# A change to a kernel

A Trainium2 kernel in Tile. Each change is traced through the code before it is run; then its result is given, and at the end why.

## The inputs

From the reference program:

~~~python
D_MODEL = 2048
BATCH = 1
SEQ = 256
DEPTH = 1
N_MEM = 256
D_MIX = 2 * D_MODEL
D_SSD = D_MIX // 2
D_SC = D_MIX - D_SSD
SSD_HEADDIM = 64
SSD_HEADS = D_SSD // SSD_HEADDIM
SSD_GROUPS = 4
SSD_STATE = 128
SSD_CONV = 4
SSD_CHUNK = 256
D_XBC = D_SSD + 2 * SSD_GROUPS * SSD_STATE
DT_MIN = 1e-3
DT_MAX = 1e-1
SC_CONV = 3
SC_GROUPS = 16
XA_HEADS = 4
XA_HEADDIM = 128
D_XA = XA_HEADS * XA_HEADDIM
D_FF = ((8 * D_MODEL + 3 * 256 - 1) // (3 * 256)) * 256
NORM_EPS = 1e-5
D_IN_PROJ = D_SSD + D_XBC + SSD_HEADS + 3 * D_SC
IN_SPLITS = [D_SSD,
             D_SSD + D_XBC,
             D_SSD + D_XBC + SSD_HEADS,
             D_SSD + D_XBC + SSD_HEADS + D_SC,
             D_SSD + D_XBC + SSD_HEADS + 2 * D_SC]
CHUNK = 64
Q_BLOCK = 128
HEAD_DIM = 64
N_HEADS_DIFF = D_MODEL // (4 * HEAD_DIM)
N_HEADS_SB = D_MODEL // (4 * HEAD_DIM)
N_HEADS_CH = D_MODEL // (4 * HEAD_DIM)
DIFF_WIDTH = N_HEADS_DIFF * 2 * HEAD_DIM
SB_WIDTH = N_HEADS_SB * HEAD_DIM
def setup_inputs(seed=0):
    out = dict(first_inputs(seed))
    for name, value in second_inputs(seed + 1).items():
        if name != "x":
            out[name + "_2"] = value
    return out
def setup_inputs(seed=0):
    import zlib
    import numpy as np
    out = dict(_drawn_inputs(seed))
    spreads = {}
    factors = {'d_skip': 6.176,
     'ssd_norm': 3.839,
     'sc_norm': 4.28,
     'mem_norm': 8.0,
     'norm_xa': 8.0,
     'norm_ffn': 4.111,
     'lambda_q2_2': 8.0,
     'lambda_k2_2': 7.822,
     'diff_subln_2': 2.747,
     'sb_norm_2': 2.841,
     'ch_norm_2': 2.889,
     'conv_b_2': 7.018,
     'lambda_q1_2': 64.0,
     'lambda_k1_2': 8.0,
     'ffn_norm_2': 3.43}
    for name, (base, spread) in spreads.items():
        noise = np.random.default_rng([zlib.crc32(name.encode()), seed]).standard_normal(out[name].shape)
        drawn = base * np.exp(spread * noise) if base else spread * noise
        out[name] = jnp.asarray(drawn.astype(out[name].dtype))
    for name, factor in factors.items():
        out[name] = (out[name] * factor).astype(out[name].dtype)
    return out
~~~

## The kernel

This version passes the check below.

~~~python
import math
from contextlib import ExitStack
import numpy as np
import concourse.bass as bass
import concourse.tile as tile
from concourse import mybir
from concourse._compat import with_exitstack
F32 = mybir.dt.float32
F32R = mybir.dt.float32r
I32 = mybir.dt.int32
AF = mybir.ActivationFunctionType
ALU = mybir.AluOpType
AX = mybir.AxisListType
P = 128
T = 256
D = 2048
NB = D // P
DFF = 5632
NFB = DFF // P
NXBC = 3072 // P
HEADS = 32
EPS = 1e-5
EPS2 = 1e-6
MASKED = -1e30
_PCOLS = [
    ("norm_mix", 16), ("norm_xa", 16), ("norm_ffn", 16), ("norm_final", 16), ("mem_norm", 16),
    ("attn_norm_2", 16), ("ffn_norm_2", 16), ("final_norm_2", 16),
    ("ssd_conv_w", 4 * NXBC), ("ssd_conv_b", NXBC), ("ssd_norm", 16), ("sc_norm", 16),
    ("sc_conv_w", 3 * 16), ("conv_w_2", 3 * NFB), ("conv_b_2", NFB),
    ("diff_subln_2", 1), ("sb_norm_2", 4), ("ch_norm_2", 4),
    ("dt_bias", HEADS), ("a_log", HEADS), ("d_skip", HEADS),
    ("lambda_q1_2", 64), ("lambda_k1_2", 64), ("lambda_q2_2", 64), ("lambda_k2_2", 64),
]
_POFF = {}
_n = 0
for _k, _w in _PCOLS:
    _POFF[_k] = _n
    _n += _w
NPAR = _n
NGAIN = 128
_CCOLS = [("ident", 128), ("triu", 128), ("ones", 128), ("triu2", 128), ("step", 128)]
_LCOLS = [("strict", 384), ("dist", 384)]
_COFF = {}
_n = 0
for _k, _w in _CCOLS:
    _COFF[_k] = _n
    _n += _w
NCST = _n
_WEIGHTS = {
    "w_in": (D, [(0, 2048, 512), (2048, 5120, 256), (5152, 11296, 256)]),
    "w_out": (2 * D, [(0, D, 256)]),
    "w_q": (D, [(0, 512, 256)]), "w_k": (D, [(0, 512, 256)]), "w_v": (D, [(0, 512, 512)]),
    "w_o": (512, [(0, D, 256)]),
    "w_gate": (D, [(0, DFF, 256)]), "w_up": (D, [(0, DFF, 256)]), "w_down": (DFF, [(0, D, 256)]),
    "w_qkv_2": (D, [(0, 2048, 256), (2048, 3072, 512), (3072, 4096, 256), (4096, 4608, 512),
                    (4608, 5632, 256), (5632, 6144, 512)]),
    "w_o_2": (D, [(0, D, 256)]),
    "w_gate_2": (D, [(0, DFF, 256)]), "w_up_2": (D, [(0, DFF, 256)]), "w_down_2": (DFF, [(0, D, 256)]),
}
def _tile_index(name, r0, c0):
    rows, parts = _WEIGHTS[name]
    n = 0
    for a, b, width in parts:
        per = rows * width // (1024 * P)
        if a <= c0 < b:
            return n + (c0 - a) // width * per + r0 * width // (1024 * P)
        n += (b - a) // width * per
    raise ValueError((name, r0, c0))
@with_exitstack
def block_kernel(ctx: ExitStack, tc: tile.TileContext, g: dict, out: bass.AP, dump=None):
    nc = tc.nc
    V, S, PE = nc.vector, nc.scalar, nc.tensor
    cp = ctx.enter_context(tc.tile_pool(name="cp", bufs=1))
    wp = ctx.enter_context(tc.tile_pool(name="wp", bufs=3))
    big = ctx.enter_context(tc.tile_pool(name="big", bufs=1))
    tp = ctx.enter_context(tc.tile_pool(name="tp", bufs=2))
    mmp = ctx.enter_context(tc.tile_pool(name="mmp", bufs=2, space=bass.MemoryType.PSUM))
    sdp = ctx.enter_context(tc.tile_pool(name="sdp", bufs=4, space=bass.MemoryType.PSUM))
    dr = ctx.enter_context(tc.tile_pool(name="dr", bufs=1, space=bass.MemoryType.DRAM))
    def r32(ap):
        return ap.bitcast(F32)
    def over(ap, n):
        return ap.unsqueeze(1).broadcast_to([ap.shape[0], n, ap.shape[1]])
    ident = cp.tile([P, P], F32, name="ident")
    nc.scalar.dma_start(ident, g["consts"][:, 0:P])
    gains = cp.tile([P, NGAIN], F32, name="gains")
    nc.scalar.dma_start(gains, g["params"][:, 0:NGAIN])
    cst = cp.tile([P, NCST - P], F32, name="cst")
    par = cp.tile([P, NPAR - NGAIN], F32, name="par")
    def C(name):
        o = _COFF[name] - P
        return cst[:, o:o + dict(_CCOLS)[name]]
    def pcol(name, j=0, n=1):
        o = _POFF[name] + j
        return gains[:, o:o + n] if o < NGAIN else par[:, o - NGAIN:o - NGAIN + n]
    ones = C("ones")
    triu1 = cst[:, 0:256]
    cbmask = cst[:, 0:384]
    cnt = [0]
    def nm(s):
        cnt[0] += 1
        return f"{s}_{cnt[0]}"
    def x_tile(tag, bufs):
        return big.tile([P, 4, 512], F32R, name=nm(tag), tag=tag, bufs=bufs)
    def q_tile(shape, name="q"):
        return big.tile(shape, F32, name=nm(name), tag="Q", bufs=8)
    def a_tile(dt=F32R):
        return big.tile([P, 4, 512], dt, name=nm("A"), tag="A", bufs=5)
    def v_tile():
        return big.tile([P, 4, 512], F32R, name=nm("V"), tag="V", bufs=3)
    def tmp(w, tag, bufs=2, dt=F32, parts=P):
        shape = [parts] + (list(w) if isinstance(w, (list, tuple)) else [w])
        return tp.tile(shape, dt, name=nm(tag), tag=tag, bufs=bufs)
    def bank(shape, pool=None, tag="sd"):
        return (pool or sdp).tile(shape, F32, name=nm(tag), tag=tag)
    def rsqrt(v, n):
        i = tmp(n, "rq_i", dt=I32)
        V.tensor_scalar(i, v.bitcast(I32), 1, None, ALU.arith_shift_right)
        V.tensor_scalar(i, i, -1.0, float(0x5F3759DF), ALU.mult, ALU.add)
        y = i.bitcast(F32)
        for it in range(3):
            w = tmp(n, "rq_w")
            V.tensor_tensor(w, y, y, ALU.mult)
            V.scalar_tensor_tensor(w, w, -0.5, v, ALU.mult, ALU.mult)
            y2 = tmp(n, "rq_y", bufs=4)
            V.scalar_tensor_tensor(y2, w, 1.5, y, ALU.add, ALU.mult)
            y = y2
        return y
    def mean_eps(ps, n, width, eps):
        v = tmp(n, "rq_v")
        V.tensor_scalar(v, ps, 1.0 / width, eps, ALU.mult, ALU.add)
        return v
    def tok_sums(sq_list, into, col):
        for h in range(2):
            PE.matmul(into[:, h, col:col + 1], sq_list[:, h * P:(h + 1) * P], ones[:, 0:1],
                      start=True, stop=True)
    def spread(r_tok_cols):
        ps = bank([P, 256])
        for h in range(2):
            dg = tmp(P, "diag")
            V.tensor_scalar(dg, ident, r_tok_cols[h], None, ALU.mult)
            PE.matmul(ps[:, h * P:(h + 1) * P], ones, dg, start=True, stop=True)
        return ps
    side = []
    rate = [1]
    def step():
        while side:
            try:
                next(side[0])
                return
            except StopIteration:
                side.pop(0)
    def tick():
        for _ in range(rate[0]):
            step()
    def flush():
        while side:
            step()
    def split_w(raw, shape):
        wh = wp.tile(shape, F32R, name=nm("wh"), tag="wh", bufs=3)
        wl = wp.tile(shape, F32R, name=nm("wl"), tag="wl", bufs=3)
        S.activation(wh, raw, AF.Copy)
        V.tensor_tensor(wl, raw, r32(wh), ALU.subtract)
        return wh, wl
    def load_w(w, r0, c0, nk, cols):
        raw = wp.tile([P, nk, cols], F32, name=nm("raw"), tag="raw", bufs=4)
        nc.sync.dma_start(raw, g[w][_tile_index(w, r0, c0)].rearrange("p (k n) -> p k n", k=nk))
        return split_w(raw, [P, nk, cols])
    def products(ps, wh, wl, xt, first, last):
        for j in range(2):
            for k in range(4):
                PE.matmul(ps[:, j, :], wh[:, k, j * P:(j + 1) * P], xt[:, k, :], start=first and k == 0, stop=False)
        for j in range(2):
            for k in range(4):
                PE.matmul(ps[:, j, 0:256], wl[:, k, j * P:(j + 1) * P], xt[:, k, 0:256],
                          start=False, stop=last and k == 3)
    def project_f(w, r0, c0, xts):
        ps = mmp.tile([P, 2, 512], F32, name=nm("mm"), tag="mm")
        nk = len(xts)
        for kt, xt in enumerate(xts):
            wh, wl = load_w(w, r0 + 512 * kt, c0, 4, 256)
            products(ps, wh, wl, xt, kt == 0, kt == nk - 1)
            tick()
        return ps
    def project_s(w, r0, c0, xt):
        ps = mmp.tile([P, 2, 256], F32, name=nm("mm"), tag="mm")
        wh, wl = load_w(w, r0, c0, 4, 256)
        for part, (a, o) in enumerate(((wh, 0), (wh, 256), (wl, 0))):
            for j in range(2):
                for k in range(4):
                    PE.matmul(ps[:, j, :], a[:, k, j * P:(j + 1) * P], xt[:, k, o:o + 256],
                              start=part == 0 and j == 0 and k == 0, stop=part == 2 and j == 1 and k == 3)
        tick()
        return ps
    def total(ps):
        t = tmp((2, 256), "t2", 5)
        S.activation(t, ps[:, :, 256:512], AF.Copy)
        V.tensor_tensor(t, ps[:, :, 0:256], t, ALU.add)
        return t
    def project_t(w, r0, c0, xts):
        ps = mmp.tile([P, 2, 512], F32, name=nm("mm"), tag="mm")
        nk = 2 * len(xts)
        for kt in range(nk):
            wh, wl = load_w(w, r0 + 256 * kt, c0, 2, 512)
            xt = xts[kt // 2]
            for t in range(2):
                for kk in range(2):
                    k = 2 * (kt % 2) + kk
                    hi = xt[:, k, t * P:(t + 1) * P]
                    lo = xt[:, k, 256 + t * P:256 + (t + 1) * P]
                    PE.matmul(ps[:, t, :], hi, wh[:, kk, :], start=kt == 0 and kk == 0, stop=False)
                    PE.matmul(ps[:, t, :], lo, wh[:, kk, :], start=False, stop=False)
                    PE.matmul(ps[:, t, :], hi, wl[:, kk, :], start=False, stop=kt == nk - 1 and kk == 1)
            tick()
        return [ps[:, 0, :], ps[:, 1, :]]
    def split_scaled(dst, j, src, gcol):
        S.activation(dst[:, j, 0:256], src, AF.Copy, scale=gcol)
        V.scalar_tensor_tensor(dst[:, j, 256:512], src, gcol, r32(dst[:, j, 0:256]), ALU.mult, ALU.subtract)
    def split_plain(dst, j, n, src):
        S.activation(dst[:, j:j + n, 0:256], src, AF.Copy)
        V.tensor_tensor(dst[:, j:j + n, 256:512], src, r32(dst[:, j:j + n, 0:256]), ALU.subtract)
    class Norm:
        def __init__(self, gain=None):
            self.acc = None
            self.gain = gain
        def add(self, blk, src):
            sq = tmp((2, 256), "t2", 5)
            if self.gain is None:
                S.activation(sq, src, AF.Square)
            else:
                for j in range(2):
                    S.activation(sq[:, j, :], src[:, j, :], AF.Square, scale=pcol(self.gain, blk + j))
            if self.acc is None:
                self.acc = tp.tile([P, 256], F32, name=nm("ssq"), tag="ssq", bufs=2)
                V.tensor_tensor(self.acc, sq[:, 0, :], sq[:, 1, :], ALU.add)
            else:
                V.tensor_tensor(self.acc, self.acc, sq[:, 0, :], ALU.add)
                V.tensor_tensor(self.acc, self.acc, sq[:, 1, :], ALU.add)
        def sums(self):
            ps = bank([P, 2, 1])
            tok_sums(self.acc, ps, 0)
            return ps[:, :, 0]
    def keep_tok(y, name):
        t = tp.tile([P, 2], F32, name=nm(name), tag="rtok", bufs=4)
        V.tensor_copy(t, y)
        return t
    def keep_spread(r_tok, mult=None):
        ps = spread([r_tok[:, h:h + 1] for h in range(2)])
        t = tp.tile([P, 256], F32, name=nm("rB"), tag="rB", bufs=2)
        S.activation(t, ps, AF.Copy)
        return t
    def finish_norm(nrm, eps):
        r = keep_tok(rsqrt(mean_eps(nrm.sums(), 2, D, eps), 2), "rtok")
        return r, keep_spread(r)
    def dbg(name, ap):
        if dump is not None and name in dump:
            nc.sync.dma_start(dump[name], ap)
    def flat(t):
        return t.rearrange("p a b -> p (a b)")
    def norm_heads(ops, nh, eps, gains, dst):
        wd_h = 512 // nh
        ss = tmp((2, nh), "hss")
        for t in range(2):
            sq = tmp((2, 256), "t2", 5)
            S.activation(flat(sq), ops[t], AF.Square)
            V.tensor_reduce(ss[:, t, :], flat(sq).rearrange("p (h d) -> p h d", d=wd_h), AX.X, ALU.add)
            yield
        r = rsqrt(mean_eps(flat(ss), 2 * nh, wd_h, eps), 2 * nh)
        yield
        o = q_tile([P, 2, 512], "o")
        for t in range(2):
            V.tensor_tensor(o[:, t, :].rearrange("p (h d) -> p h d", d=wd_h),
                            ops[t].rearrange("p (h d) -> p h d", d=wd_h),
                            r[:, t * nh:(t + 1) * nh].unsqueeze(2).broadcast_to([P, nh, wd_h]), ALU.mult)
        yield
        for b in range(2):
            ps = bank([P, 2, 256])
            for j in range(2):
                for t in range(2):
                    c = (2 * b + j) * P
                    PE.transpose(ps[:, j, t * P:(t + 1) * P], o[:, t, c:c + P], ident)
            for j in range(2):
                split_scaled(dst, 2 * b + j, ps[:, j, :], gains[2 * b + j])
            yield
    xts = []
    nrm = Norm()
    def next_x(n):
        xin = q_tile([P, 4, 256], "xin")
        for b in range(2):
            s_ = slice(2 * b, 2 * b + 2)
            nc.scalar.dma_start(xin[:, s_, :], g["x"][n][:, s_, :])
        xt = x_tile("X", 4)
        for j in range(4):
            split_scaled(xt, j, xin[:, j, :], pcol("norm_mix", 4 * n + j))
        for b in range(2):
            nrm.add(4 * n + 2 * b, xin[:, 2 * b:2 * b + 2, :])
        xts.append(xt)
    def first_groups(c0):
        pss = [mmp.tile([P, 2, 512], F32, name=nm("mm"), tag="mm") for _ in range(2)]
        for kt in range(4):
            next_x(kt)
            if kt == 1:
                nc.scalar.dma_start(cst, g["consts"][:, P:NCST])
                nc.scalar.dma_start(par, g["params"][:, NGAIN:NPAR])
            for i, ps in enumerate(pss):
                wh, wl = load_w("w_in", 512 * kt, c0 + 256 * i, 4, 256)
                products(ps, wh, wl, xts[kt], kt == 0, kt == 3)
        return pss
    xpad = [cp.tile([P, 2, 259], F32, name=f"xpad{i}") for i in range(2)]
    for t in xpad:
        nc.gpsimd.memset(t[:, :, 0:3], 0.0)
    pad_i = [0]
    def next_pad():
        pad_i[0] += 1
        return xpad[pad_i[0] % 2]
    def conv_silu(c0, blk0, dst, pss=None):
        for b in range(2):
            xp = next_pad()
            ps = pss[b] if pss else project_f("w_in", 0, c0 + 256 * b, xts)
            V.tensor_tensor(xp[:, :, 3:259], total(ps), over(rB, 2), ALU.mult)
            acc = tmp((2, 256), "t2", 5)
            for j in range(2):
                blk = blk0 + 2 * b + j
                tap = [pcol("ssd_conv_w", i * NXBC + blk) for i in range(4)]
                S.activation(acc[:, j, :], xp[:, j, 0:256], AF.Identity, scale=tap[0],
                             bias=pcol("ssd_conv_b", blk))
                for i in range(1, 4):
                    V.scalar_tensor_tensor(acc[:, j, :], xp[:, j, i:i + 256], tap[i], acc[:, j, :],
                                           ALU.mult, ALU.add)
            S.activation(dst[:, 2 * b:2 * b + 2, :], acc, AF.Silu)
    dt = cp.tile([P, 2, 32], F32, name="dt")
    acs_t = cp.tile([P, 2, 32], F32, name="acs_t")
    acs_dram = dr.tile([32, 256], F32, name="acs_dram")
    def time_steps():
        wd = wp.tile([P, 16, 32], F32, name="wd", tag="raw", bufs=4)
        nc.scalar.dma_start(wd, g["w_dt"].rearrange("p (k n) -> p k n", k=16))
        wdh, wdl = split_w(wd, [P, 16, 32])
        dps = bank([P, 512])
        for k in range(16):
            if k % 8 == 7:
                yield
            xt = xts[k // 4]
            PE.matmul(dps[0:32, :], wdh[:, k, :], xt[:, k % 4, :], start=k == 0, stop=False)
            PE.matmul(dps[0:32, 0:256], wdl[:, k, :], xt[:, k % 4, 0:256], start=False, stop=k == 15)
        dpt = tmp((2, 256), "t2", 5)
        S.activation(dpt[0:32, 0, :], dps[0:32, 256:512], AF.Copy)
        V.tensor_tensor(dpt[0:32, 0, :], dps[0:32, 0:256], dpt[0:32, 0, :], ALU.add)
        yield
        dps = bank([P, 2, 32])
        for t in range(2):
            PE.transpose(dps[:, t, :], dpt[0:32, 0, t * P:(t + 1) * P], ident[0:32, 0:32])
        dtw = tp.tile([P, 8, 2, 32], F32, name="dtw", tag="t2", bufs=5)
        z = dtw[:, 0, :, :]
        for t in range(2):
            V.scalar_tensor_tensor(z[:, t, :], dps[:, t, :], r_tok[:, t:t + 1], pcol("dt_bias", 0, HEADS),
                                   ALU.mult, ALU.add)
        yield
        e = dtw[:, 1, :, :]
        S.activation(e, z, AF.Abs)
        S.activation(e, e, AF.Exp, scale=-1.0)
        s = dtw[:, 2, :, :]
        V.tensor_scalar(s, e, 2.0, None, ALU.add)
        V.reciprocal(s, s)
        V.tensor_tensor(s, s, e, ALU.mult)
        yield
        s2 = dtw[:, 3, :, :]
        V.tensor_tensor(s2, s, s, ALU.mult)
        q = dtw[:, 4, :, :]
        V.tensor_scalar(q, s2, 1.0 / 17, None, ALU.mult)
        for c in (15, 13, 11, 9, 7, 5, 3):
            V.scalar_tensor_tensor(q, q, 1.0 / c, s2, ALU.add, ALU.mult)
        V.scalar_tensor_tensor(q, q, 1.0, s, ALU.add, ALU.mult)
        V.tensor_scalar(z, z, 0.0, None, ALU.max)
        V.scalar_tensor_tensor(dt, q, 2.0, z, ALU.mult, ALU.add)
        yield
        ea = tmp(32, "dt_ea", 1)
        S.activation(ea, pcol("a_log", 0, HEADS), AF.Exp)
        dA = dtw[:, 5, :, :]
        V.scalar_tensor_tensor(dA, dt, -1.0, over(ea, 2), ALU.mult, ALU.mult)
        yield
        aps = bank([P, 256])
        PE.matmul(aps[0:32, :], dA[:, 0, :], triu1, start=True, stop=False)
        PE.matmul(aps[0:32, 128:256], dA[:, 1, :], triu1[:, 0:128], start=False, stop=True)
        acs = tmp((2, 256), "t2", 5)[:, 0, :]
        V.tensor_copy(acs[0:32, :], aps[0:32, :])
        nc.scalar.dma_start(acs_dram, acs[0:32, :])
        tps = bank([P, 2, 32])
        PE.matmul(tps[:, 0, :], triu1[:, 0:128], dA[:, 0, :], start=True, stop=True)
        PE.matmul(tps[:, 1, :], ones, dA[:, 0, :], start=True, stop=False)
        PE.matmul(tps[:, 1, :], triu1[:, 0:128], dA[:, 1, :], start=False, stop=True)
        V.tensor_copy(acs_t, tps)
    pss = first_groups(4096)
    r_tok, rB = finish_norm(nrm, EPS)
    side.append(time_steps())
    BC = []
    for i in range(2):
        t = q_tile([P, 4, 256], "BC")
        conv_silu(4096 + 512 * i, 16 + 4 * i, t, None if i else pss)
        BC.append(t)
    Bt, Ct = BC
    zx = []
    for gi in range(4):
        zt = a_tile(F32)
        banks = project_t("w_in", 0, 512 * gi, xts)
        for t in range(2):
            S.activation(zt[:, t, :], banks[t], AF.Silu, scale=r_tok[:, t:t + 1])
        xs = zt.rearrange("p a b -> p (a b)")[:, 1024:2048].rearrange("p (a b) -> p a b", a=4)
        conv_silu(2048 + 512 * gi, 4 * gi, xs)
        zx.append((zt, xs))
    def ssd_group(gi):
        zt, xs = zx[gi]
        cps = bank([P, 384])
        PE.matmul(cps[:, 0:256], Bt[:, gi, 0:128], Ct[:, gi, :], start=True, stop=True)
        PE.matmul(cps[:, 256:384], Bt[:, gi, 128:256], Ct[:, gi, 128:256], start=True, stop=True)
        cb = tmp(384, "w384", 3)
        V.tensor_tensor(cb, cps, cbmask, ALU.mult)
        yield
        xdt = q_tile([P, 2, 512], "xdt")
        xsd = q_tile([P, 2, 512], "xsd")
        for t in range(2):
            ps = bank([P, 512])
            for j in range(4):
                PE.transpose(ps[:, j * P:(j + 1) * P], xs[:, j, t * P:(t + 1) * P], ident)
            p8 = ps.rearrange("p (h d) -> p h d", d=64)
            V.tensor_tensor(xdt[:, t, :].rearrange("p (h d) -> p h d", d=64), p8,
                            dt[:, t, 8 * gi:8 * gi + 8].unsqueeze(2).broadcast_to([P, 8, 64]), ALU.mult)
            V.tensor_tensor(xsd[:, t, :].rearrange("p (h d) -> p h d", d=64), p8,
                            pcol("d_skip", 8 * gi, 8).unsqueeze(2).broadcast_to([P, 8, 64]), ALU.mult)
            yield
        yps = [bank([P, 512]) for _ in range(2)]
        for pr in range(4):
            h0 = 8 * gi + 2 * pr
            row = tmp((2, 256), "t2", 5)
            nc.scalar.dma_start(row, acs_dram[h0:h0 + 2, :].partition_broadcast(P))
            dec = tmp((2, 384), "dec")
            for i in range(2):
                V.tensor_scalar(dec[:, i, 0:256], row[:, i, :], acs_t[:, 0, h0 + i:h0 + i + 1], 0.0,
                                ALU.subtract, ALU.min)
                V.tensor_scalar(dec[:, i, 256:384], row[:, i, 128:256], acs_t[:, 1, h0 + i:h0 + i + 1], 0.0,
                                ALU.subtract, ALU.min)
            S.activation(dec, dec, AF.Exp)
            yield
            V.tensor_tensor(dec, dec, over(cb, 2), ALU.mult)
            for i in range(2):
                c = 64 * (2 * pr + i)
                PE.matmul(yps[0][:, c:c + 64], dec[:, i, 0:128], xdt[:, 0, c:c + 64], start=True, stop=True)
                PE.matmul(yps[1][:, c:c + 64], dec[:, i, 128:256], xdt[:, 0, c:c + 64], start=True, stop=False)
                PE.matmul(yps[1][:, c:c + 64], dec[:, i, 256:384], xdt[:, 1, c:c + 64], start=False, stop=True)
            yield
        ss = tmp(2, "ss")
        for t in range(2):
            V.tensor_tensor(xsd[:, t, :], yps[t], xsd[:, t, :], ALU.add)
            V.tensor_tensor(xsd[:, t, :], xsd[:, t, :], r32(zt[:, t, :]), ALU.mult)
            junk = tmp((2, 256), "t2", 5)
            S.activation(flat(junk), xsd[:, t, :], AF.Square, accum_out=ss[:, t:t + 1])
            yield
        rg = rsqrt(mean_eps(ss, 2, 512, EPS), 2)
        yield
        yt = a_tile()
        for t in range(2):
            V.tensor_scalar(xsd[:, t, :], xsd[:, t, :], rg[:, t:t + 1], None, ALU.mult)
        yield
        for b in range(2):
            ps = bank([P, 2, 256])
            for j in range(2):
                for t in range(2):
                    c = (2 * b + j) * P
                    PE.transpose(ps[:, j, t * P:(t + 1) * P], xsd[:, t, c:c + P], ident)
            for j in range(2):
                split_scaled(yt, 2 * b + j, ps[:, j, :], pcol("ssd_norm", 4 * gi + 2 * b + j))
            yield
        ys.append(yt)
    rB2 = tp.tile([P, 256], F32, name="rB2", tag="t1", bufs=1)
    V.tensor_tensor(rB2, rB, rB, ALU.mult)
    def sc_norm(j, u):
        ops = []
        for t in range(2):
            ps = bank([P, 512])
            for i in range(4):
                PE.transpose(ps[:, i * P:(i + 1) * P], u[:, i, t * P:(t + 1) * P], ident)
            ops.append(ps)
        yield
        vt = a_tile() if j == 3 else v_tile()
        yield from norm_heads(ops, 4, EPS, [pcol("sc_norm", 4 * j + i) for i in range(4)], vt)
        vs.append(vt)
    def sc_group(j):
        cu = q_tile([P, 4, 258], "cu")
        nc.gpsimd.memset(cu[:, :, 0:2], 0.0)
        u = q_tile([P, 4, 256], "u")
        for b in range(2):
            V.tensor_tensor(u[:, 2 * b:2 * b + 2, :], total(project_f("w_in", 0, 5152 + 512 * j + 256 * b, xts)),
                            over(rB2, 2), ALU.mult)
        for b in range(2):
            V.tensor_tensor(cu[:, 2 * b:2 * b + 2, 2:258], total(project_f("w_in", 0, 9248 + 512 * j + 256 * b, xts)),
                            u[:, 2 * b:2 * b + 2, :], ALU.mult)
            for i in (2 * b, 2 * b + 1):
                blk = 4 * j + i
                tap = [pcol("sc_conv_w", t * 16 + blk) for t in range(3)]
                S.activation(u[:, i, :], cu[:, i, 0:256], AF.Copy, scale=tap[0])
                for t in (1, 2):
                    V.scalar_tensor_tensor(u[:, i, :], cu[:, i, t:t + 256], tap[t], u[:, i, :], ALU.mult, ALU.add)
        for b in range(2):
            s_ = slice(2 * b, 2 * b + 2)
            V.tensor_tensor(u[:, s_, :], u[:, s_, :], over(rB, 2), ALU.mult)
            V.tensor_tensor(u[:, s_, :], total(project_f("w_in", 0, 7200 + 512 * j + 256 * b, xts)), u[:, s_, :],
                            ALU.mult)
        side.append(sc_norm(j, u))
    flush()
    ys, vs = [], []
    for j in range(4):
        side.append(ssd_group(j))
        sc_group(j)
    H = []
    for n in range(4):
        ht = q_tile([P, 4, 256], "h")
        nc.sync.dma_start(ht, g["x"][n])
        H.append(ht)
    def add_res(n, w, r0, acts, after=None):
        for b in range(2):
            s_ = slice(2 * b, 2 * b + 2)
            if len(acts) == 1:
                ps = project_s(w, r0, 512 * n + 256 * b, acts[0])
                V.tensor_tensor(H[n][:, s_, :], H[n][:, s_, :], ps, ALU.add)
            else:
                ps = project_f(w, r0, 512 * n + 256 * b, acts)
                for part in range(2):
                    V.tensor_tensor(H[n][:, s_, :], H[n][:, s_, :], ps[:, :, 256 * part:256 * part + 256], ALU.add)
            if after is not None:
                after(n, b, H[n][:, s_, :])
    class NextX:
        def __init__(self, gain, norms):
            self.tiles = []
            self.gain = gain
            self.norms = norms
        def __call__(self, n, b, src):
            if b == 0:
                self.tiles.append(x_tile("X", 4))
            for j in range(2):
                split_scaled(self.tiles[n], 2 * b + j, src[:, j, :], self.gain(4 * n + 2 * b + j))
            for nrm in self.norms:
                nrm.add(4 * n + 2 * b, src)
    mts = []
    mem_r = {}
    def memory():
        nrm_m = Norm()
        for n in range(4):
            src = q_tile([P, 4, 256], "mem")
            nc.scalar.dma_start(src, g["mem"][n])
            yield
            mt = a_tile()
            for b in range(2):
                for j in (2 * b, 2 * b + 1):
                    split_scaled(mt, j, src[:, j, :], pcol("mem_norm", 4 * n + j))
                nrm_m.add(4 * n + 2 * b, src[:, 2 * b:2 * b + 2, :])
                yield
            mts.append(mt)
        mem_r["tok"], mem_r["B"] = finish_norm(nrm_m, EPS)
    while len(ys) < 4:
        step()
    for n in range(4):
        add_res(n, "w_out", 0, ys)
    flush()
    side.append(memory())
    nrm = Norm()
    nx = NextX(lambda j: pcol("norm_xa", j), [nrm])
    xts = nx.tiles
    for n in range(4):
        add_res(n, "w_out", 2048, vs, nx)
    flush()
    rm_tok, rmB = mem_r["tok"], mem_r["B"]
    r_tok, rB = finish_norm(nrm, EPS)
    for n in range(4):
        dbg(f"h1_{n}", H[n])
    kf = q_tile([P, 4, 256], "kf")
    for b in range(2):
        V.tensor_tensor(kf[:, 2 * b:2 * b + 2, :], total(project_f("w_k", 0, 256 * b, mts)), over(rmB, 2),
                        ALU.mult)
    qf = q_tile([P, 4, 256], "qf")
    for b in range(2):
        V.tensor_tensor(qf[:, 2 * b:2 * b + 2, :], total(project_f("w_q", 0, 256 * b, xts)), over(rB, 2),
                        ALU.mult)
    scale = 128.0 ** -0.5
    pTs = []
    def xa_softmax():
        sps, pts = [], []
        for h in range(4):
            ps = bank([P, 2, 256])
            for t in range(2):
                PE.matmul(ps[:, t, :], qf[:, h, t * P:(t + 1) * P], kf[:, h, :], start=True, stop=True)
            sps.append(ps)
        yield
        for ps in sps:
            mx = tmp(2, "mx")
            V.tensor_reduce(mx, ps, AX.X, ALU.max)
            V.tensor_scalar(mx, mx, -scale, None, ALU.mult)
            pt = tmp((2, 256), "t2", 5)
            sm = tmp(2, "sm")
            for t in range(2):
                S.activation(pt[:, t, :], ps[:, t, :], AF.Exp, bias=mx[:, t:t + 1], scale=scale,
                             accum_out=sm[:, t:t + 1])
            V.reciprocal(sm, sm)
            for t in range(2):
                V.tensor_scalar(pt[:, t, :], pt[:, t, :], sm[:, t:t + 1], None, ALU.mult)
            pts.append(pt)
            yield
        for h, pt in enumerate(pts):
            ps = bank([P, 2, 256])
            for m in range(2):
                for t in range(2):
                    PE.transpose(ps[:, m, t * P:(t + 1) * P], pt[:, t, m * P:(m + 1) * P], ident)
            if h % 2 == 0:
                pT2 = q_tile([P, 4, 256], "pT")
            pT = pT2[:, 2 * (h % 2):2 * (h % 2) + 2, :]
            S.activation(pT, ps, AF.Copy)
            pTs.append(pT)
            yield
    rate[0] = 2
    side.append(xa_softmax())
    vm = q_tile([P, 2, 512], "vm")
    banks = project_t("w_v", 0, 0, mts)
    for t in range(2):
        S.activation(vm[:, t, :], banks[t], AF.Copy, scale=rm_tok[:, t:t + 1])
    flush()
    rate[0] = 1
    ot = a_tile()
    for b in range(2):
        ps = bank([P, 2, 256])
        for j in range(2):
            h = 2 * b + j
            for m in range(2):
                PE.matmul(ps[:, j, :], vm[:, m, h * P:(h + 1) * P], pTs[h][:, m, :], start=m == 0, stop=m == 1)
        split_plain(ot, 2 * b, 2, ps)
    nrm = Norm()
    nx = NextX(lambda j: pcol("norm_ffn", j), [nrm])
    xts = nx.tiles
    for n in range(4):
        add_res(n, "w_o", 0, [ot], nx)
    r_tok, rB = finish_norm(nrm, EPS)
    for n in range(4):
        dbg(f"h2_{n}", H[n])
    def feed_forward(wg, wu, wd_, rB, xts, conv, after):
        groups = [[0, 1, 2, 3], [4, 5, 6, 7], [8, 9, 10]]
        for gi, grp in enumerate(groups):
            acts = []
            for f in grp:
                sg = q_tile([P, 4, 256], "sg")
                for b in range(2):
                    s_ = slice(2 * b, 2 * b + 2)
                    gt = total(project_f(wg, 0, 512 * f + 256 * b, xts))
                    if not conv:
                        V.tensor_tensor(gt, gt, over(rB, 2), ALU.mult)
                        S.activation(sg[:, s_, :], gt, AF.Silu)
                        continue
                    xp = next_pad()
                    V.tensor_tensor(xp[:, :, 3:259], gt, over(rB, 2), ALU.mult)
                    gt = tmp((2, 256), "t2", 5)
                    for j in range(2):
                        blk = 4 * f + 2 * b + j
                        tap = [pcol("conv_w_2", i * NFB + blk) for i in range(3)]
                        S.activation(gt[:, j, :], xp[:, j, 1:257], AF.Identity, scale=tap[0],
                                     bias=pcol("conv_b_2", blk))
                        for i in (1, 2):
                            V.scalar_tensor_tensor(gt[:, j, :], xp[:, j, 1 + i:257 + i], tap[i], gt[:, j, :],
                                                   ALU.mult, ALU.add)
                    S.activation(sg[:, s_, :], gt, AF.Silu)
                at = a_tile()
                for b in range(2):
                    s_ = slice(2 * b, 2 * b + 2)
                    V.tensor_tensor(sg[:, s_, :], sg[:, s_, :], over(rB, 2), ALU.mult)
                    V.tensor_tensor(sg[:, s_, :], total(project_f(wu, 0, 512 * f + 256 * b, xts)), sg[:, s_, :],
                                    ALU.mult)
                    split_plain(at, 2 * b, 2, sg[:, s_, :])
                acts.append(at)
            for n in range(4):
                add_res(n, wd_, 2048 * gi, acts, after if gi == 2 else None)
    nrm1, nrm2 = Norm(), Norm("norm_final")
    gg = cp.tile([P, 16], F32, name="gg")
    V.tensor_tensor(gg, pcol("norm_final", 0, 16), pcol("attn_norm_2", 0, 16), ALU.mult)
    nx = NextX(lambda j: gg[:, j:j + 1], [nrm1, nrm2])
    feed_forward("w_gate", "w_up", "w_down", rB, xts, False, nx)
    for n in range(4):
        dbg(f"h3_{n}", H[n])
    r1 = keep_tok(rsqrt(mean_eps(nrm1.sums(), 2, D, EPS), 2), "r1")
    m2 = tmp(2, "m2")
    V.tensor_tensor(m2, nrm2.sums(), r1, ALU.mult)
    V.tensor_tensor(m2, m2, r1, ALU.mult)
    r2 = rsqrt(mean_eps(m2, 2, D, EPS2), 2)
    r_tok = tp.tile([P, 2], F32, name="r12", tag="rtok", bufs=4)
    V.tensor_tensor(r_tok, r1, r2, ALU.mult)
    rB = keep_spread(r_tok)
    r1B = keep_spread(r1)
    xts = nx.tiles
    wqkv = "w_qkv_2"
    lc = q_tile([P, 2, 384], "lc")
    nc.scalar.dma_start(lc, g["masks"])
    strict, dist = lc[:, 0, :], lc[:, 1, :]
    lam = cp.tile([P, 4], F32, name="lam")
    for i in range(2):
        pr = tmp(64, "lamp", 1)
        V.tensor_tensor(pr, pcol(f"lambda_q{i + 1}_2", 0, 64), pcol(f"lambda_k{i + 1}_2", 0, 64), ALU.mult)
        V.tensor_reduce(lam[:, i:i + 1], pr, AX.X, ALU.add)
    S.activation(lam[:, 0:2], lam[:, 0:2], AF.Exp)
    lam_init = 0.8 - 0.6 * math.exp(-0.3 * 0)
    V.scalar_tensor_tensor(lam[:, 2:3], lam[:, 1:2], -lam_init, lam[:, 0:1], ALU.add, ALU.subtract)
    nlam = lam[:, 2:3]
    subg = cp.tile([P, 1], F32, name="subg")
    V.tensor_scalar(subg, pcol("diff_subln_2"), 1.0 - lam_init, None, ALU.mult)
    def qk_group(c0, dst, qscale):
        for b in range(2):
            V.scalar_tensor_tensor(dst[:, 2 * b:2 * b + 2, :], total(project_f(wqkv, 0, c0 + 256 * b, xts)), qscale,
                                   over(rB, 2), ALU.mult, ALU.mult)
    def v_group(c0, dst):
        banks = project_t(wqkv, 0, c0, xts)
        for t in range(2):
            S.activation(dst[:, t, :], banks[t], AF.Copy, scale=r_tok[:, t:t + 1])
    def view(t, o, a, b):
        return flat(t)[:, o:o + a * b].rearrange("p (a b) -> p a b", a=a)
    KH = ((0, 0, 128), (1, 128, 256))
    def probs_T(w, dstw):
        ps = bank([P, 384])
        for i in range(3):
            PE.transpose(ps[:, i * P:(i + 1) * P], w[:, i * P:(i + 1) * P], ident)
        S.activation(dstw, ps, AF.Copy)
    def times_v(ops, c, wT, v, vc, width):
        PE.matmul(ops[0][:, c:c + width], wT[:, 0:128], v[:, 0, vc:vc + width], start=True, stop=True)
        PE.matmul(ops[1][:, c:c + width], wT[:, 128:256], v[:, 0, vc:vc + width], start=True, stop=False)
        PE.matmul(ops[1][:, c:c + width], wT[:, 256:384], v[:, 1, vc:vc + width], start=False, stop=True)
    def softmax_parts(sc, n, sm, mx):
        for t, c, w in KH:
            V.tensor_reduce(mx[:, t, :], sc[:, :, c:c + w], AX.X, ALU.max, negate=True)
            for i in range(n):
                S.activation(sc[:, i, c:c + w], sc[:, i, c:c + w], AF.Exp, bias=mx[:, t, i:i + 1],
                             accum_out=sm[:, t, i:i + 1])
        V.reciprocal(sm, sm)
    def diff_heads(half, vv):
        ops = None
        for hh in range(4):
            h = 4 * half + hh
            sc = tmp((2, 384), "dec")
            for c in range(2):
                rows = slice(64 * c, 64 * c + 64)
                ps = bank([P, 384])
                PE.matmul(ps[:, 0:128], qa8[rows, h, 0:128], ka8[rows, h, 0:128], start=True, stop=True)
                PE.matmul(ps[:, 128:384], qa8[rows, h, 128:256], ka8[rows, h, 0:256], start=True, stop=True)
                V.scalar_tensor_tensor(sc[:, c, :], dist, float(2.0 ** -(h + 1)), ps, ALU.mult, ALU.add)
            yield
            sm, mx = tmp((2, 2), "sm2"), tmp((2, 2), "mx2")
            softmax_parts(sc, 2, sm, mx)
            yield
            wt = tmp(384, "w384", 3)
            for t, c, w in KH:
                V.tensor_scalar(sc[:, 1, c:c + w], sc[:, 1, c:c + w], sm[:, t, 1:2], nlam, ALU.mult, ALU.mult)
                V.scalar_tensor_tensor(wt[:, c:c + w], sc[:, 0, c:c + w], sm[:, t, 0:1], sc[:, 1, c:c + w],
                                       ALU.mult, ALU.add)
            yield
            wT = tmp(384, "w384", 3)
            probs_T(wt, wT)
            yield
            if hh == 0:
                ops = [bank([P, 512]) for _ in range(2)]
            times_v(ops, P * hh, wT, vv, P * hh, P)
            yield
        yt = v_tile()
        yield from norm_heads(ops, 4, EPS, [subg] * 4, yt)
        y2.append(yt)
    qa, ka, va = a_tile(F32), a_tile(F32), a_tile(F32)
    qa8, ka8 = view(qa, 0, 8, 256), view(ka, 0, 8, 256)
    y2 = []
    for half in range(2):
        qk_group(512 * half, qa8[:, 4 * half:4 * half + 4, :], 0.125)
        qk_group(1024 + 512 * half, ka8[:, 4 * half:4 * half + 4, :], 1.0)
        vv = view(va, 1024 * half, 2, 512)
        v_group(2048 + 512 * half, vv)
        side.append(diff_heads(half, vv))
    qkb, vqc = a_tile(F32), a_tile(F32)
    qb, kb = view(qkb, 0, 4, 256), view(qkb, 1024, 4, 256)
    vb, qc = view(vqc, 0, 2, 512), view(vqc, 1024, 4, 256)
    qk_group(3072, qb, 0.125)
    qk_group(3584, kb, 1.0)
    v_group(4096, vb)
    def sb_heads():
        ops = [bank([P, 512]) for _ in range(2)]
        for quad in range(2):
            zts, ets = [], []
            for pr in range(2):
                zt = q_tile([P, 2, 384], "zt")
                et = q_tile([P, 2, 384], "et")
                for i in range(2):
                    h = 4 * quad + 2 * pr + i
                    rows = slice(64 * i, 64 * i + 64)
                    ps = bank([P, 384])
                    PE.matmul(ps[:, 0:256], kb[rows, h // 2, 0:128], qb[rows, h // 2, :], start=True, stop=True)
                    PE.matmul(ps[:, 256:384], kb[rows, h // 2, 128:256], qb[rows, h // 2, 128:256],
                              start=True, stop=True)
                    V.tensor_tensor(zt[:, i, :], ps, strict, ALU.add)
                S.activation(et, zt, AF.Abs)
                S.activation(et, et, AF.Exp, scale=-1.0)
                zts.append(zt)
                ets.append(et)
                yield
            for pr in range(2):
                S.activation(ets[pr], ets[pr], AF.Ln, bias=1.0)
                V.scalar_tensor_tensor(ets[pr], zts[pr], 0.0, ets[pr], ALU.max, ALU.add)
                yield
            for pr in range(2):
                zt = zts[pr]
                for i in range(2):
                    L = ets[pr][:, i, :]
                    ps = bank([P, 384])
                    PE.matmul(ps[:, 0:256], C("step"), L[:, 0:256], start=True, stop=False)
                    PE.matmul(ps[:, 128:256], ones, L[:, 256:384], start=False, stop=True)
                    PE.matmul(ps[:, 256:384], C("step"), L[:, 256:384], start=True, stop=True)
                    V.tensor_tensor(zt[:, i, :], zt[:, i, :], ps, ALU.subtract)
                S.activation(zt, zt, AF.Exp)
                yield
                for i in range(2):
                    h = 4 * quad + 2 * pr + i
                    times_v(ops, 64 * h, zt[:, i, :], vb, 64 * h, 64)
                yield
        yt = v_tile()
        yield from norm_heads(ops, 8, EPS2, [pcol("sb_norm_2", j) for j in range(4)], yt)
        y2.append(yt)
    side.append(sb_heads())
    kvc = a_tile(F32)
    kc, vc = view(kvc, 0, 4, 256), view(kvc, 1024, 2, 512)
    qk_group(4608, qc, 0.125)
    qk_group(5120, kc, 1.0)
    v_group(5632, vc)
    rel = g["rel"]
    def ch_heads():
        ops = [bank([P, 512]) for _ in range(2)]
        for pr in range(4):
            bt = q_tile([P, 2, 384], "bt")
            for t, c, w in KH:
                nc.scalar.dma_start(bt[:, :, c:c + w],
                                    bass.AP(tensor=rel.tensor, offset=2 * pr * 511 + 128,
                                            ap=[[1, P], [511, 2], [1, w]]))
                V.memset(bt[0:64, :, c:c + 64], MASKED)
            sc = tmp((2, 384), "dec")
            for i in range(2):
                rows = slice(64 * i, 64 * i + 64)
                ps = bank([P, 384])
                PE.matmul(ps[:, 0:128], qc[rows, pr, 0:128], kc[rows, pr, 0:128], start=True, stop=True)
                PE.matmul(ps[:, 128:384], qc[rows, pr, 128:256], kc[rows, pr, 0:256], start=True, stop=True)
                for t, c, w in KH:
                    V.tensor_tensor(sc[:, i, c:c + w], ps[:, c:c + w], bt[:, i, c:c + w][:, ::-1], ALU.add)
            yield
            sm, mx = tmp((2, 2), "sm2"), tmp((2, 2), "mx2")
            softmax_parts(sc, 2, sm, mx)
            yield
            for i in range(2):
                h = 2 * pr + i
                for t, c, w in KH:
                    V.tensor_scalar(sc[:, i, c:c + w], sc[:, i, c:c + w], sm[:, t, i:i + 1], None, ALU.mult)
                wT = tmp(384, "w384", 3)
                probs_T(sc[:, i, :], wT)
                yield
                times_v(ops, 64 * h, wT, vc, 64 * h, 64)
                yield
        yt = a_tile()
        yield from norm_heads(ops, 8, EPS2, [pcol("ch_norm_2", j) for j in range(4)], yt)
        y2.append(yt)
    while len(y2) < 3:
        step()
    rate[0] = 2
    side.append(ch_heads())
    for n in range(4):
        for j in range(4):
            V.scalar_tensor_tensor(H[n][:, j, :], H[n][:, j, :], pcol("norm_final", 4 * n + j), r1B,
                                   ALU.mult, ALU.mult)
    y3 = y2[0:3]
    for n in range(4):
        add_res(n, "w_o_2", 0, y3)
    flush()
    nrm = Norm()
    nx = NextX(lambda j: pcol("ffn_norm_2", j), [nrm])
    xts = nx.tiles
    for n in range(4):
        add_res(n, "w_o_2", 1536, y2[3:4], nx)
    r_tok, rB = finish_norm(nrm, EPS2)
    for n in range(4):
        dbg(f"h4_{n}", H[n])
    nrm_f = Norm()
    outs = []
    def after2(n, b, src):
        nrm_f.add(4 * n + 2 * b, src)
        o = src
        for j in range(2):
            S.activation(o[:, j, :], src[:, j, :], AF.Copy, scale=pcol("final_norm_2", 4 * n + 2 * b + j))
        outs.append(o)
    feed_forward("w_gate_2", "w_up_2", "w_down_2", rB, xts, True, after2)
    rf = rsqrt(mean_eps(nrm_f.sums(), 2, D, EPS2), 2)
    rfB = keep_spread(rf)
    for n in range(4):
        for b in range(2):
            o = outs[2 * n + b]
            V.tensor_tensor(o, o, over(rfB, 2), ALU.mult)
            (nc.sync, nc.scalar)[b].dma_start(out[n][:, 2 * b:2 * b + 2, :], o)
def _tiled(w, width):
    nk = 1024 // width
    k = w.shape[0] // (nk * P)
    return (np.reshape(w, (k, nk, P, -1, width)).transpose(3, 0, 2, 1, 4)).reshape(-1, P, 1024)
def _blocks(a):
    return np.reshape(a, (T, 4, 4, P)).transpose(1, 3, 2, 0)
def _by_feature(a):
    return np.ascontiguousarray(np.reshape(a, (-1, P)).T)
def _on_all(a):
    return np.broadcast_to(np.reshape(a, (1, -1)), (P, np.size(a)))
def _consts():
    p = np.arange(P)[:, None]
    f = np.arange(P)[None, :]
    triu = (p <= f).astype(np.float32)
    strict = np.where(p >= f, MASKED, 0.0)
    parts = {"ident": p == f, "triu": triu, "ones": np.ones((P, P)), "triu2": triu, "step": p >= f,
             "strict": np.concatenate([strict, np.zeros((P, P)), strict], axis=1)}
    dist = []
    for q0, n in ((0, 128), (128, 256)):
        q = q0 + np.arange(P)[:, None]
        k = np.arange(n)[None, :]
        dist.append(np.where(k // 64 <= q // 64, -np.abs(q - k).astype(np.float64), MASKED))
    parts["dist"] = np.concatenate(dist, axis=1)
    return (np.concatenate([np.asarray(parts[n], np.float32) for n, _ in _CCOLS], axis=1),
            np.stack([np.asarray(parts[n], np.float32) for n, _ in _LCOLS], axis=1))
def _layout(inputs):
    a = {"x": _blocks(inputs["x"]), "mem": _blocks(inputs["mem"])}
    for n, (rows, parts) in _WEIGHTS.items():
        w = np.reshape(inputs[n], (rows, -1))
        a[n] = np.concatenate([_tiled(w[:, c0:c1], width) for c0, c1, width in parts])
    a["w_dt"] = np.reshape(inputs["w_in"], (16, P, -1))[:, :, 5120:5152].transpose(1, 0, 2).reshape(P, 512)
    wide = ("dt_bias", "a_log", "d_skip", "lambda_q1_2", "lambda_k1_2", "lambda_q2_2", "lambda_k2_2")
    a["params"] = np.concatenate([_on_all(inputs[n]) if n in wide else _by_feature(inputs[n])
                                  for n, _ in _PCOLS], axis=1)
    table = np.reshape(inputs["rel_bias_2"], (8, 192))
    a["rel"] = np.pad(table, ((0, 0), (255 - 63, 255 - 128)), mode="edge")
    a["consts"], a["masks"] = _consts()
    return {n: np.ascontiguousarray(v) for n, v in a.items()}
def kernel(**inputs):
    import concourse.bacc as bacc
    from concourse.bass_utils import run_bass_kernel_spmd
    nc = bacc.Bacc("TRN2", target_bir_lowering=False, num_devices=1)
    arrays, g = {}, {}
    for name, a in _layout(inputs).items():
        arrays[f"in_{name}_dram"] = a
        g[name] = nc.dram_tensor(f"in_{name}_dram", a.shape, mybir.dt.from_np(a.dtype), kind="ExternalInput").ap()
    out = nc.dram_tensor("out_0_dram", (4, P, 4, T), F32, kind="ExternalOutput").ap()
    with tile.TileContext(nc, schedule_with_timeline_sim=True) as tc:
        block_kernel(tc, g, out)
    r = run_bass_kernel_spmd(nc, [arrays], core_ids=[0])
    return r.results[0]["out_0_dram"].transpose(3, 0, 2, 1).reshape(1, T, D)
~~~

## The check

Each version is built for the chip and then run in the instruction-level simulator with its race detector on. The run must end, and the outputs must be finite and agree with the reference within bounds. A version can fail by a data race, a semaphore race, a deadlock, NaN or inf, wrong values, a read of memory that it has not written, or a refusal by the build. The simulator fills memory that was never written with NaN and refuses most reads of bytes that still belong to an earlier tile. Tile gives a tile its slot at its first write; tiles of one tag take their slots in the order in which the code first writes them, while other ready work may be reordered; a deadlock over slots is found when the kernel is built. The race detector takes semaphore waits and drains, with what follows from them, as order. Queue order serves between TensorE's matmuls and transposes, except in the row-tile case below; on another engine it does not order a compute instruction's write after an earlier compute instruction's read, whatever the distance. It also counts as data races, when nothing orders them, two engines on one PSUM bank and 32-partition quadrant, reads included; two matmuls from different row tiles of one tiling mode into one bank and quadrant; and two Pool instructions in which different Q7 cores both read or both write the same 16 partitions, the cores being counted from each operand's start partition. A wait on an engine's compute instruction covers its earlier compute instructions. Most reads of SBUF or PSUM bytes last written under another tensor's name are refused, padding included.

## Change 1, to the kernel above

~~~diff
--- before.py
+++ after.py
@@ -82,7 +82,6 @@
     def over(ap, n):
         return ap.unsqueeze(1).broadcast_to([ap.shape[0], n, ap.shape[1]])
     ident = cp.tile([P, P], F32, name="ident")
-    nc.scalar.dma_start(ident, g["consts"][:, 0:P])
     gains = cp.tile([P, NGAIN], F32, name="gains")
     nc.scalar.dma_start(gains, g["params"][:, 0:NGAIN])
     cst = cp.tile([P, NCST - P], F32, name="cst")
@@ -220,9 +219,10 @@
         S.activation(dst[:, j:j + n, 0:256], src, AF.Copy)
         V.tensor_tensor(dst[:, j:j + n, 256:512], src, r32(dst[:, j:j + n, 0:256]), ALU.subtract)
     class Norm:
-        def __init__(self, gain=None):
+        def __init__(self, gain=None, eng=None):
             self.acc = None
             self.gain = gain
+            self.eng = eng or V
         def add(self, blk, src):
             sq = tmp((2, 256), "t2", 5)
             if self.gain is None:
@@ -232,10 +232,10 @@
                     S.activation(sq[:, j, :], src[:, j, :], AF.Square, scale=pcol(self.gain, blk + j))
             if self.acc is None:
                 self.acc = tp.tile([P, 256], F32, name=nm("ssq"), tag="ssq", bufs=2)
-                V.tensor_tensor(self.acc, sq[:, 0, :], sq[:, 1, :], ALU.add)
+                self.eng.tensor_tensor(self.acc, sq[:, 0, :], sq[:, 1, :], ALU.add)
             else:
-                V.tensor_tensor(self.acc, self.acc, sq[:, 0, :], ALU.add)
-                V.tensor_tensor(self.acc, self.acc, sq[:, 1, :], ALU.add)
+                self.eng.tensor_tensor(self.acc, self.acc, sq[:, 0, :], ALU.add)
+                self.eng.tensor_tensor(self.acc, self.acc, sq[:, 1, :], ALU.add)
         def sums(self):
             ps = bank([P, 2, 1])
             tok_sums(self.acc, ps, 0)
@@ -283,28 +283,35 @@
                 split_scaled(dst, 2 * b + j, ps[:, j, :], gains[2 * b + j])
             yield
     xts = []
-    nrm = Norm()
+    nrm = Norm(eng=nc.gpsimd)
+    xins = []
     def next_x(n):
         xin = q_tile([P, 4, 256], "xin")
+        xt = x_tile("X", 4)
         for b in range(2):
             s_ = slice(2 * b, 2 * b + 2)
-            nc.scalar.dma_start(xin[:, s_, :], g["x"][n][:, s_, :])
-        xt = x_tile("X", 4)
+            (nc.sync, nc.scalar)[b if n < 1 else 0].dma_start(xin[:, s_, :], g["x"][n][:, s_, :])
         for j in range(4):
             split_scaled(xt, j, xin[:, j, :], pcol("norm_mix", 4 * n + j))
-        for b in range(2):
-            nrm.add(4 * n + 2 * b, xin[:, 2 * b:2 * b + 2, :])
         xts.append(xt)
+        xins.append(xin)
+    def add_x(n):
+        for b in range(2):
+            nrm.add(4 * n + 2 * b, xins[n][:, 2 * b:2 * b + 2, :])
     def first_groups(c0):
         pss = [mmp.tile([P, 2, 512], F32, name=nm("mm"), tag="mm") for _ in range(2)]
         for kt in range(4):
             next_x(kt)
-            if kt == 1:
+            if kt == 2:
+                nc.scalar.dma_start(ident, g["consts"][:, 0:P])
                 nc.scalar.dma_start(cst, g["consts"][:, P:NCST])
                 nc.scalar.dma_start(par, g["params"][:, NGAIN:NPAR])
             for i, ps in enumerate(pss):
                 wh, wl = load_w("w_in", 512 * kt, c0 + 256 * i, 4, 256)
                 products(ps, wh, wl, xts[kt], kt == 0, kt == 3)
+            if kt:
+                add_x(kt - 1)
+        add_x(3)
         return pss
     xpad = [cp.tile([P, 2, 259], F32, name=f"xpad{i}") for i in range(2)]
     for t in xpad:
@@ -618,8 +625,8 @@
     side.append(xa_softmax())
     vm = q_tile([P, 2, 512], "vm")
     banks = project_t("w_v", 0, 0, mts)
-    for t in range(2):
-        S.activation(vm[:, t, :], banks[t], AF.Copy, scale=rm_tok[:, t:t + 1])
+    S.activation(vm[:, 0, :], banks[0], AF.Copy, scale=rm_tok[:, 0:1])
+    V.tensor_scalar(vm[:, 1, :], banks[1], rm_tok[:, 1:2], None, ALU.mult)
     flush()
     rate[0] = 1
     ot = a_tile()
@@ -772,6 +779,10 @@
         vv = view(va, 1024 * half, 2, 512)
         v_group(2048 + 512 * half, vv)
         side.append(diff_heads(half, vv))
+    for n in range(4):
+        for j in range(4):
+            V.scalar_tensor_tensor(H[n][:, j, :], H[n][:, j, :], pcol("norm_final", 4 * n + j), r1B,
+                                   ALU.mult, ALU.mult)
     qkb, vqc = a_tile(F32), a_tile(F32)
     qb, kb = view(qkb, 0, 4, 256), view(qkb, 1024, 4, 256)
     vb, qc = view(vqc, 0, 2, 512), view(vqc, 1024, 4, 256)
@@ -825,7 +836,6 @@
     kc, vc = view(kvc, 0, 4, 256), view(kvc, 1024, 2, 512)
     qk_group(4608, qc, 0.125)
     qk_group(5120, kc, 1.0)
-    v_group(5632, vc)
     rel = g["rel"]
     def ch_heads():
         ops = [bank([P, 512]) for _ in range(2)]
@@ -860,14 +870,11 @@
         yt = a_tile()
         yield from norm_heads(ops, 8, EPS2, [pcol("ch_norm_2", j) for j in range(4)], yt)
         y2.append(yt)
+    side.append(ch_heads())
+    rate[0] = 2
+    v_group(5632, vc)
     while len(y2) < 3:
         step()
-    rate[0] = 2
-    side.append(ch_heads())
-    for n in range(4):
-        for j in range(4):
-            V.scalar_tensor_tensor(H[n][:, j, :], H[n][:, j, :], pcol("norm_final", 4 * n + j), r1B,
-                                   ALU.mult, ALU.mult)
     y3 = y2[0:3]
     for n in range(4):
         add_res(n, "w_o_2", 0, y3)
~~~

### Trace

1. The diff, hunk by hunk.
 - The `ident` load leaves the top of the kernel.
 - `Norm` gains `eng`, defaulting to `V`; its three accumulating adds go to `self.eng` (tags `ssq`, `t2`).
 - The first `nrm` runs on `nc.gpsimd`. `next_x` allocates `xt` before the DMAs, splits them over sync and scalar for n=0 and uses sync alone later. `add_x` takes the sums out of `next_x`.
 - `first_groups` loads `ident`, `cst` and `par` at `kt == 2` and calls `add_x` one trip late.
 - `vm[:, 1, :]` is scaled on VectorE from PSUM.
 - The `H *= norm_final * r1B` loop moves to just after the `diff_heads` loop.
 - `v_group(5632, vc)` moves behind `side.append(ch_heads())` and `rate[0] = 2`.

2. Is `ident` read before its new load? The readers are `spread`, `PE.transpose` and `time_steps`. The earliest is `finish_norm(nrm, EPS)`, called after `first_groups` returns. The load sits in trip kt=2. `ones`, in `cst`, is loaded in the same trip and first read in `tok_sums`. `gains` keeps its early load, and `norm_mix` occupies columns 0 to 15 of it. The DMA write is traced before every reader, so Tile attaches the waits.

3. Are the GpSimd adds legal? `sq` is a `t2` tile in SBUF, written by `S.activation(sq, src, AF.Square)`, and `self.acc` is SBUF fp32. The Trainium skill's GPSIMD page denies PSUM, and no operand here is in PSUM. Each add uses 128 partitions from partition 0, so each core reads back its own partitions. Tile also tracks the `acc` dependency. Clear.

4. Does the delayed `add_x` break a slot? Four `xin` tiles use Q slots, of 8, and stay live until `add_x(3)`. Trips: kt=0 has no add; kt=1 does `add_x(0)`; kt=3 does `add_x(2)`; then `add_x(3)`. `xins[n]` is filled before each use. The X tag has 4 buffers for 4 `xt`. Nothing waits on a later tile.

5. `V.tensor_scalar(vm[:, 1, :], banks[1], rm_tok[:, 1:2], None, ALU.mult)`: VectorE has one tensor input from PSUM, an SBUF pointer scalar and an SBUF output, which is legal. `banks[0]` and `banks[1]` are separate 2 KiB banks of the `[P, 2, 512]` tile, so the ScalarE and VectorE reads hit different banks. No collision.

6. The `H` loop: does anything between the old and new place read the unscaled `H`? `qk_group`, `v_group`, `sb_heads` and `ch_heads` use `xts`, `rB`, `r_tok` and the views. `add_res(n, "w_o_2", ...)` is the next user of `H`. `r1B` is made after `rB`, both in `rB` (2 slots), and the next `rB` allocation comes in the later `finish_norm`. Same values result.

7. The last hunk. `vc` is `view(kvc, 1024, 2, 512)`; its only writer is `S.activation(dst[:, t, :], banks[t], AF.Copy, ...)` in `v_group`, after `project_t` has returned. `project_t` itself calls `tick()` in each trip: `nk = 2 * len(xts)` = 8 trips, and rate 2 gives 16 steps. Question: can these steps reach `times_v(ops, 64 * h, wT, vc, 64 * h, 64)` in `ch_heads`? That depends on what `side` still holds, so it must be counted.

8. Yields. `norm_heads`: 2 (squares) + 1 (rsqrt) + 1 (scaling) + 2 (transposes) = 6. `diff_heads`: 4 heads × 5 + 6 = 26. `sb_heads`: per quad 2 + 2 + 2×2 = 8, two quads 16, plus 6 = 22. A StopIteration costs no step, since `step` pops and continues with the next generator. `side` was empty before the attention, because of `flush()` after `w_v` and no append since.

9. Running the steps at rate 1. Each `qk_group` gives 2 × 4 = 8 ticks, each `v_group` 8.
 - `diff_heads(0)` is appended after half 0. Half 1 gives 24 ticks: 24 of its 26 are used, 2 remain.
 - `diff_heads(1)` is appended. Groups 3072, 3584 and 4096 give 24: 2 finish the first, 22 go to the second, 4 remain.
 - `sb_heads` is appended. Groups 4608 and 5120 give 16: 4 finish `diff_heads(1)`, 12 go to `sb_heads`, 10 remain.

10. Now `ch_heads` is appended and `v_group(5632, vc)` starts. Trips kt=0 to 4 spend 10 steps, the rest of `sb_heads`. At kt=5 the first step ends `sb_heads`, pops it and runs `ch_heads` to its first yield (`bt`, scores). The second runs `softmax_parts`. At kt=6 the first step does `probs_T` for i=0, and the second runs `times_v` with `vc`. At kt=7 come `probs_T` and `times_v` for i=1.

11. What do those matmuls read? `v[:, 0, vc:vc + width]` and `v[:, 1, ...]` lie in elements 1024 to 2047 of `kvc`. `qk_group(5120, kc, 1.0)` has written only elements 0 to 1023. The `S.activation` filling the upper half is traced after all 8 trips, so Tile sees the matmul as an earlier read and orders the write behind it. The bytes therefore hold whatever an earlier A-tag tile left (A has 5 slots, and `qa`, `ka`, `va`, `qkb`, `vqc` precede `kvc`), last written under another name. The check refuses such a read.

12. Could slots fail sooner? `kvc` takes the slot of an A tile released by the finished `diff_heads`. `ch_heads` takes its two `ops` banks only after `sb_heads` is finished in trace order. The old order finished `v_group` before the append, so `vc` was always written first. No cycle appears.

13. Weighing: the start-up hunks, the VectorE `vm` scaling and the earlier `H` loop close. The early `times_v` on unwritten `vc` follows from fixed Python order, so it holds on every schedule. The forecast is a refused read of another tile's bytes at the PE matmul, before any output is compared.

Verdict before the run: it reads memory that it has not written, or goes out of bounds (chance of passing: 3 in 100).

### Result

The version read memory that it had not written, or went out of bounds.

~~~text
RuntimeError: Attempt to read data for sbuf tensor A_2611_16131 (id: 2379) accessed memory that's potentially conflicting with
  - A_2276_14236 (line 107, id: 2089)
~~~

## Trying a fix

Steps 10 and 11 found this fault: `A_2611_16131` is likely `kvc`, read where `A_2276_14236`, an earlier tile of tag A, wrote last. The repair must put `v_group(5632, vc)` before `side.append(ch_heads())`; `diff_heads` and `sb_heads` already follow their value groups.

~~~diff
--- before.py
+++ after.py
@@ -871,7 +871,7 @@
         yield from norm_heads(ops, 8, EPS2, [pcol("ch_norm_2", j) for j in range(4)], yt)
         y2.append(yt)
-    side.append(ch_heads())
     rate[0] = 2
     v_group(5632, vc)
+    side.append(ch_heads())
     while len(y2) < 3:
         step()
~~~

Every read of `vc` is now traced after both `S.activation` writes, so Tile orders them. The 16 steps at rate 2 cover the 10 left of `sb_heads` and its end, so `y2` holds three tiles before `ch_heads` joins. Slot order is that of the passing kernel there. Left over is a fault elsewhere in the change, such as wrong values from the Pool sums, hidden by the early stop; steps 2 to 6 found none, so it weighs little. Chance of passing: 93 in 100.

The patched version passed the check.

The run confirms that the patch cures the fault: every read of `vc` now follows its writes. No chip run was made. The patch gives up the six `ch_heads` steps inside `v_group(5632, vc)`. "The repair must put" is too strong: `rate[0] = 2` behind `v_group` would do, its 8 steps falling within the 10 left. The pass covers the other hunks together; none was tested alone.

## Why change 1 failed

The rule that decides is the stated check: most reads of bytes last written under another tensor's name are refused. Tile keeps the traced order of a read and a write of the same bytes, so a read traced before its intended writer stays before it. The passing kernel finished `v_group` before appending `ch_heads`, so `vc` was always filled first. A chip would be harmed by the failing code's own order: heads 0 and 1 would multiply stale data (not run).

The trace in hindsight. Steps 7 to 11 decided it, and their count of yields holds. Step 4 overstates one point, on which nothing turned: each `xin` is last read by its own `add_x(n)`, so only the fourth stays live until `add_x(3)`. The result bears out step 11: the bytes still belong to an earlier A tile. The patched version keeps the other hunks and passes, which agrees with steps 2 to 6 on the check.

To carry over. When a generator is queued before the call that fills a tile it reads, count the steps that all ticks up to that write, the call's own included, give it: a read traced before the write is kept before it by Tile.
